# A change to a kernel

A Trainium2 kernel in raw Bass. Each change is traced through the code before it is run; then its result is given, and at the end why.

## The inputs

From the reference program:

~~~python
D_MODEL = 2048
BATCH = 1
SEQ = 256
DEPTH = 1
NUM_MIXERS = 2
EPS = 1e-6
ATT_HEAD_DIM = 64
ATT_Q_HEADS = D_MODEL // ATT_HEAD_DIM
ATT_KV_HEADS = ATT_Q_HEADS // 8
ATT_GROUP = ATT_Q_HEADS // ATT_KV_HEADS
WINDOW = 128
ATT_BLOCK = WINDOW
ROPE_THETA = 10000.0
QKV_WIDTH = (ATT_Q_HEADS + 2 * ATT_KV_HEADS) * ATT_HEAD_DIM
SSM_D_INNER = 2 * D_MODEL
SSM_HEAD_DIM = 64
SSM_HEADS = SSM_D_INNER // SSM_HEAD_DIM
SSM_GROUPS = 8
SSM_HEADS_PER_GROUP = SSM_HEADS // SSM_GROUPS
SSM_STATE = 128
SSM_CONV = 4
SSM_CHUNK = 256
SSM_CONV_DIM = SSM_D_INNER + 2 * SSM_GROUPS * SSM_STATE
SSM_IN_WIDTH = SSM_D_INNER + SSM_CONV_DIM + SSM_HEADS
SSM_NORM_GROUP = SSM_D_INNER // SSM_GROUPS
D_FF = -(-(8 * D_MODEL) // (3 * 256)) * 256
N_ATTN_LAYERS = (DEPTH + NUM_MIXERS - 1) // NUM_MIXERS
N_SSM_LAYERS = DEPTH // NUM_MIXERS
DEPTH_2 = 2
CHUNK = 64
N_A_LAYERS = DEPTH_2 // 2
N_B_LAYERS = DEPTH_2 - N_A_LAYERS
A_INNER = 2 * D_MODEL
A_HEADS = 8
A_DV = A_INNER // A_HEADS
def setup_inputs(seed=0):
    out = dict(first_inputs(seed))
    for name, value in second_inputs(seed + 1).items():
        if name != "x":
            out[name + "_2"] = value
    return out
def setup_inputs(seed=0):
    import zlib
    import numpy as np
    out = dict(_drawn_inputs(seed))
    spreads = {}
    factors = {'mixer_norm': 8.0,
     'ffn_norm': 5.032,
     'attn_q_norm': 8.0,
     'attn_k_norm': 8.0,
     'attn_sinks': 21.608,
     'g_post_2': 23.848,
     'a_conv_b_2': 64.0,
     'a_g_head_2': 31.608,
     'kv_ada_b_2': 17.595,
     'kv_g_2': 37.927,
     'ada_b_2': 6.431,
     'g_pre_2': 5.75,
     'a_conv_w_2': 3.17,
     'b_rel_2': 4.819}
    for name, (base, spread) in spreads.items():
        noise = np.random.default_rng([zlib.crc32(name.encode()), seed]).standard_normal(out[name].shape)
        drawn = base * np.exp(spread * noise) if base else spread * noise
        out[name] = jnp.asarray(drawn.astype(out[name].dtype))
    for name, factor in factors.items():
        out[name] = (out[name] * factor).astype(out[name].dtype)
    return out
~~~

## The kernel

This version passes the check below. Parts that the changes do not touch are left out, as marked.

~~~python
from contextlib import ExitStack
import numpy as np
import concourse.bass as bass
from concourse import mybir
F32 = mybir.dt.float32
F32R = mybir.dt.float32r
BF16 = mybir.dt.bfloat16
I32 = mybir.dt.int32
ALU = mybir.AluOpType
ACT = mybir.ActivationFunctionType
AX = mybir.AxisListType
D = 2048
EPS = 1e-6
# ... lines 14 to 25 left out
NROW = 208
VSH0, VSC0, VGT0, VSHK, VSCK, VSH1, VSC1, VGT1 = range(8)
COLS = {VSH0: 0, VSC0: 1, VSHK: 2, VSCK: 3, VSH1: 4, VSC1: 5}
FFN_GROUPS = [(0, 4), (4, 4), (8, 3)]
YT_ATT, YT_FFN, YT_MIX, YT_KV, YT_BAND = 0, (12, 20, 28), (34, 42), 50, 58
PAIRS = [(0, 0, 4), (1, 0, 2), (1, 2, 2)]
# ... lines 32 to 37 left out
        self.engine = engine
        self.met = {}
    def wait_ge(self, sem, value):
        if value > self.met.get(id(sem), 0):
            self.met[id(sem)] = value
            self.engine.wait_ge(sem, value)
# ... lines 44 to 55 left out
def ticks(n):
    for _ in range(n):
        yield
# ... lines 59 to 73 left out
        ks = list(range(2 * f0, 2 * (f0 + n)))
# ... lines 75 to 129 left out
        for i, (kind, what, _) in enumerate(stream):
# ... lines 131 to 139 left out
        self.lower = []
# ... lines 141 to 155 left out
def score(plan):
    at = {"g": 0, "chunk": 0, "rows": 0}
    def half(g, name, k, j, par, first, last, need, ts, end):
        return ("half", g, j, name, 2 * k + j, par, first and j == 0, last and j == 1, need, ts, end if j else None)
    def unit(name, k, par, first, last, need):
# ... lines 161 to 165 left out
        for j in range(2):
            yield half(g, name, k, j, par, first, last, need(2 * k + j, 1), (0, 1), "unit")
# ... lines 168 to 180 stand in the diff
    def pairs(ver):
        return lambda kt, t: ver + kt // 2 + 1
# ... lines 183 to 189 stand in the diff
        par = at["chunk"] % 2
        at["chunk"] += 1
        for k in range(k0, nk):
            yield from unit(name, k, par, k == 0, k == nk - 1, need)
            yield from after.get(k, ())
    def outproj(name, need, nk, out, cut=(), tail=2, after=({}, {}), split=None):
# ... lines 196 to 207 left out
        for c in (2, 3):
            par = at["chunk"] % 2
            if c == 3 and split:
                at["chunk"] += 1
                for k in range(nk - 4):
                    yield from unit(name, k, par, k == 0, False, need)
# ... lines 214 to 228 stand in the diff
        yield ("upper", g + 1)
# ... lines 230 to 301 stand in the diff
        return (at["chunk"] - 1) % 2, at["g"]
    yield ("turn", 0, 0, 0)
    after = {k: [("turn", 0, k + 1, 0)] for k in range(7)}
    after[2].append(("start", "rotary"))
    after[7] = [("square_in", 0)]
# ... lines 307 to 315 left out
    yield from outproj("Y", steps(YT_ATT), 8, "wo", cut=(4, 6), tail=1,
                       after=({1: turn[0:1], 3: turn[1:2], 5: turn[2:3], 7: turn[3:4]},
                              {2: turn[4:5], 5: turn[5:6]}))
    after = {1: [("stats", 1)] + turn[6:7], 2: turn[7:8]}
# ... lines 320 to 325 stand in the diff
            ends = [last()]
            yield ("start", "ffn", f0 + f, f, YT_FFN[gi], ends, free)
# ... lines 328 to 340 stand in the diff
            if c == 0:
                yield ("start", "mix", h, ends, free)
        if h % 4 == 3:
            yield from outproj("Y", pairs(YT_MIX[h // 4]), 8, "aout%d" % (h // 4), split=norm_3 if h == 7 else None)
            free = at["g"]
# ... lines 346 to 352 stand in the diff
        yield from chunk("Y")
        yield ("start", "values", j) + last()
    free = at["g"]
# ... lines 356 to 358 left out
        for _ in range(4 if j else 0):
# ... lines 360 to 364 left out
def attention_steps(qready, at):
    begun = []
    k = 0
    while len(begun) < 12 or k <= begun[-1] + STEP_END:
        P = len(begun)
        if P < 12 and (not begun or k >= begun[-1] + (5 if P < 10 else 4)) and (P // 3, PAIRS[P % 3][0]) in qready:
            begun.append(k)
        for P, k0 in enumerate(begun):
# ... lines 373 to 376 left out
def band_order(score, turn, pv, zready):
    for s in range(20):
# ... lines 379 to 384 left out
        if s % 4 == 0 and s < 16:
            score(s // 4)
# ... lines 387 to 398 stand in the diff
def turn_parts():
    parts, rest = [], TWO_PI
# ... lines 401 to 406 left out
def build(nc, A, out):
    ctx = ExitStack()
    with ctx:
        def sb(name, shape, dt=F32):
            return ctx.enter_context(nc.sbuf_tensor(name, shape, dt))
        def sem(name):
            return ctx.enter_context(nc.semaphore(name))
# ... lines 414 to 416 left out
        XTH = sb("XTH", [128, 16, 256], F32R)
        XTL = sb("XTL", [128, 16, 256], F32R)
        YTH = sb("YTH", [128, 16, 256], F32R)
        YTL = sb("YTL", [128, 16, 256], F32R)
        X = sb("X", [128, 2, 2048])
        YA = sb("YA", [128, 2, 2048])
        GG = sb("GG", [128, 2048])
        AR = sb("AR", [128, 8576])
        ident = sb("ident", [128, 128])
        ones = sb("ones", [128, 128], F32R)
        onesf = ones[:].bitcast(F32)
# ... lines 428 to 431 left out
        mods = sb("mods", [128, 6, 16])
# ... lines 433 to 438 left out
        PS = [ctx.enter_context(nc.psum_tensor(f"PS{i}", [128, 512], F32)) for i in range(8)]
        Gb = [[PS[0], PS[1]], [PS[2], PS[3]]]
        Tb = PS[4:8]
        TB = {}
        s_w = [sem(f"s_w{i}") for i in range(NW)]
        s_x = [sem(f"s_x{i}") for i in range(8)]
        s_gain = sem("s_gain")
        s_rx = [sem(f"s_rx{i}") for i in range(8)]
        s_cols, s_rows, s_pos, s_wg, s_z, s_out = (sem(f"s_{n}") for n in ("cols", "rows", "pos", "wg", "z", "out"))
        s_hi, s_lo, s_unit, s_ada, s_row, s_sum = (sem(f"s_{n}") for n in ("hi", "lo", "unit", "ada", "row", "sum"))
        s_crow, s_scr, s_vec = (sem(f"s_{n}") for n in ("crow", "scr", "vec"))
# ... lines 450 to 456 stand in the diff
        s_qr, s_q, s_qs, s_qt, s_sm, s_p = (sem(f"s_{n}") for n in ("qr", "q", "qs", "qt", "sm", "p"))
        s_pn, s_pt, s_pv = (sem(f"s_{n}") for n in ("pn", "pt", "pv"))
        s_add, s_sq, s_sg, s_mid, s_ya, s_post = (sem(f"s_{n}") for n in ("add", "sq", "sg", "mid", "ya", "post"))
        s_gate, s_gact, s_nsel, s_mix, s_mixa, s_mr = (sem(f"s_{n}")
                                                       for n in ("gate", "gact", "nsel", "mix", "mixa", "mr"))
        s_qc0, s_qc1, s_kq, s_v20, s_v21, s_z2 = (sem(f"s_{n}") for n in ("qc0", "qc1", "kq", "v20", "v21", "z2"))
        s_bs, s_bm, s_be, s_bt, s_bo = (sem(f"s_{n}") for n in ("bs", "bm", "be", "bt", "bo"))
        def ar(off, *shape):
            n = int(np.prod(shape))
            v = AR[:, off:off + n]
            if len(shape) == 1:
                return v
            names = "abcd"[:len(shape)]
            return v.rearrange(f"p ({' '.join(names)}) -> p {' '.join(names)}",
                               **{k: s for k, s in zip(names, shape)})
        stream = weights(A)
        plan = Plan(stream)
        ssx, ssy = st[:, 0:8], st[:, 8:16]
        rst, rtmp, red = st[:, 16:18], st[:, 18:20], st[:, 20:22]
        r2, r8 = st[:, 22:24], st[:, 24:26]
        spare = st[:, 28:32]
        XS = YA[:].rearrange("p t (a k) -> p (t a) k", k=256)
        xs = lambda k: XS[:, 2 * k:2 * k + 2].rearrange("p a k -> p (a k)")
        rows = ar(8368, NROW)
# ... lines 481 to 487 stand in the diff
        CGq, SGq, CGk, SGk = (ar(7616 + 128 * i, 2, 64) for i in range(4))
# ... lines 489 to 493 left out
        QS = ar(3072, 2, 512)
# ... lines 495 to 539 left out
        ZB = ar(6144, 4, 256)
# ... lines 541 to 548 stand in the diff
            gfree = [[None, None], [None, None]]
# ... lines 550 to 554 left out
            def take(key, counted=True):
                i = min((k for k in range(4) if not busy[k]), key=lambda k: since[k])
                busy[i] = True
                if freed[i]:
                    w.wait_ge(*freed[i])
                filled[i] += counted
                TB[key] = (i, filled[i])
                return Tb[i], s_tf[i]
            def give(key, sem, value):
                i = TB[key][0]
                busy[i] = False
                turn_no[0] += 1
                since[i] = turn_no[0]
                freed[i] = (sem, value)
            def four_turns(b, src, sem):
                for j in range(2):
                    for t in range(2):
                        i = e.transpose(b[:, 256 * j + 128 * t:256 * j + 128 * t + 128], src(j, t), ident[:])
                i.then_inc(sem, 1)
            def turn_x(n, k):
# ... lines 575 to 578 left out
                w.wait_ge(s_add, 2 * (k // 2) + 2)
# ... lines 580 to 595 stand in the diff
                for t in range(2):
                    b, full = take(("kd", t))
# ... lines 598 to 617 left out
            def attn_all():
                def score_(P):
                    g, (t, j0, n) = P // 3, PAIRS[P % 3]
                    k = 128 * (1 + t)
                    banks = [take(("s", P, a)) for a in range(2)]
# ... lines 623 to 671 left out
            def gates(_):
                b, full = take("gate")
# ... lines 674 to 691 stand in the diff
                    i = e.transpose(b[:, 16 * t:16 * t + 16], GS[:, 128 * t:128 * t + 128], ident[0:16, 0:16])
# ... lines 693 to 700 left out
                e.matmul(b[:, 8:16], onesf, glf[:, 0], start=True, stop=False)
# ... lines 702 to 708 stand in the diff
                    i = e.transpose(b[0:8, 128 * t:128 * t + 128], gc[:, t], ident[:])
# ... lines 710 to 841 left out
            def out(what, c, par, _, ts):
                for t in ts:
                    if what in ("aout0", "aout1", "bout"):
                        n = ("aout0", "aout1", "bout").index(what)
                        gfree[par][t] = (s_ya, 8 * n + 2 * c + t + 1)
                    else:
                        added[0] += 1
                        gfree[par][t] = (s_add, added[0])
# ... lines 850 to 909 left out
        def scalar_program(e):
            w = Waits(e)
            tasks = Tasks()
            def full(key):
                i, n = TB[key]
                w.wait_ge(s_tf[i], n)
                return Tb[i]
            def filled(key):
                return s_tf[TB[key][0]], TB[key][1]
            n_sq = [0]
            def square(src, sums):
                if n_sq[0]:
                    w.wait_ge(s_sq, n_sq[0])
                n_sq[0] += 1
                e.activation(SQ[:], src, ACT.Square, accum_out=sums).then_inc(s_sq, 1)
            def square_x(c, t):
                square(X[:, t, 512 * c:512 * c + 512], ssx[:, 4 * t + c:4 * t + c + 1])
            def halves_T(key, kts, scale, done):
                b = full(key)
                for j, kt in enumerate(kts):
                    i = e.activation(YTH[:, kt], b[:, 256 * j:256 * j + 256], ACT.Copy,
                                     scale=1.0 if scale is None else scale(kt))
                i.then_inc(s_yh, 1)
            def turn_x(n, k, g):
# ... lines 934 to 936 left out
                else:
                    b = full(("norm", n, k))
                    w.wait_ge(s_unit, g)
                w.wait_ge(s_gain, 16)
                g0 = (CM, CF)[n] + 2 * k
                for j in range(2):
                    i = e.activation(XTH[:, 2 * k + j], b[:, 256 * j:256 * j + 256], ACT.Copy,
# ... lines 944 to 970 stand in the diff
                    yield
                    w.wait_ge(s_a2, k + 1)
                    e.activation(XTH[:, 2 * k:2 * k + 2], A2[:, k % 2], ACT.Copy).then_inc(s_xh, 1)
# ... lines 974 to 1041 left out
            def ffn(f, slot, ver, ends, free):
# ... lines 1043 to 1046 left out
                for t in range(2):
                    e.activation(SGT[:, t], Gb[ends[0][0]][t][:, :], ACT.Silu, scale=rst[:, t:t + 1]).then_inc(s_sg, 1)
                yield from ticks(21)
                for half in range(2):
                    s = 4 * slot + 2 * half
# ... lines 1052 to 1065 stand in the diff
                e.activation(gt, gt2, ACT.Ln, bias=onesf[:, 0:1]).then_inc(s_gact, 1)
                yield from ticks(7)
                w.wait_ge(s_gate, 9)
                e.activation(thr, gt2, ACT.Exp, scale=-1.0).then_inc(s_gact, 1)
                yield
            def mix(h, ends, free):
                at = lambda k, hh=h: NMV * hh + MV[k]
                w.wait_ge(s_unit, ends[0][1])
# ... lines 1074 to 1152 left out
            def band(j, free, par, g):
# ... lines 1154 to 1174 left out
                for half in range(2):
                    s = 4 * j + 2 * half
                    w.wait_ge(s_unit, free)
# ... lines 1178 to 1186 stand in the diff
                    elif what != "aout0":
                        added[0] += 1
                        if what in ("wo", "down2"):
                            w.wait_ge(s_add, added[0])
                            square_x(c, t)
            def batch(g):
                for i in plan.batch[g]:
                    kind, what, _ = stream[i]
# ... lines 1195 to 1215 left out
            for what, *a in score(plan):
# ... lines 1217 to 1230 left out
                elif what == "raw":
                    raw(*a)
                elif what == "start":
# ... lines 1234 to 1240 stand in the diff
            w = Waits(e)
            tasks = Tasks()
            n_v = [0]
            def full(key):
                i, n = TB[key]
                w.wait_ge(s_tf[i], n)
                return Tb[i]
            def filled(key):
                return s_tf[TB[key][0]], TB[key][1]
            def step(i):
                n_v[0] += 1
                i.then_inc(s_v, 1)
            def settle():
                w.wait_ge(s_v, n_v[0])
            n_y = [0]
            def lows_Y(key, kts, scale):
# ... lines 1257 to 1259 left out
                for j, kt in enumerate(kts):
                    src, h = b[:, 256 * j:256 * j + 256], YTH[:, kt].bitcast(F32)
# ... lines 1262 to 1267 left out
            def mean(sums, n_sq):
                w.wait_ge(s_sq, n_sq)
# ... lines 1270 to 1272 left out
                e.tensor_scalar(rtmp, red, 1.0 / D, EPS, ALU.mult, ALU.add).then_inc(s_rm, 1)
            def mean_rows(what, t):
# ... lines 1275 to 1283 stand in the diff
                    w.wait_ge(s_x[k], 16)
                w.wait_ge(s_xh, 8 * n + k + 1)
                w.wait_ge(s_gain, 16)
                g0 = (CM, CF)[n] + 2 * k
                for j in range(2):
                    kt = 2 * k + j
                    i = e.scalar_tensor_tensor(out=XTL[:, kt], in0=b[:, 256 * j:256 * j + 256],
                                               scalar=cols[:, g0 + j:g0 + j + 1], in1=XTH[:, kt].bitcast(F32),
                                               op0=ALU.mult, op1=ALU.subtract)
                i.then_inc(s_xt, 1)
# ... lines 1294 to 1333 stand in the diff
                        i = e.tensor_scalar(A2[:, k % 2, j], RAW[k // 2][:, kt % 4],
                                            mods[:, COLS[VSC1], kt:kt + 1], mods[:, COLS[VSH1], kt:kt + 1],
                                            ALU.mult, ALU.add)
                    i.then_inc(s_a2, 1)
                    yield
                    yield
                    w.wait_ge(s_xh, 24 + k + 1)
# ... lines 1341 to 1495 left out
            def ffn(f, slot, ver, ends, free):
                yield from ticks(16)
                par, g = ends[1]
                for t in range(2):
                    w.wait_ge(s_sg, 2 * f + t + 1)
                    w.wait_ge(s_unit, g)
                    if f:
                        w.wait_ge(*filled(("mid", f - 1, 1)))
# ... lines 1504 to 1506 left out
                for half in range(2):
# ... lines 1508 to 1518 stand in the diff
                                rows[:, RG:RG + 16].unsqueeze(1).to_broadcast([128, 2, 16]),
                                ALU.add).then_inc(s_gate, 1)
                w.wait_ge(s_gate, 2)
                e.scalar_tensor_tensor(out=gt, in0=f, scalar=-1.0, in1=f, op0=ALU.mult,
                                       op1=ALU.min).then_inc(s_gate, 1)
                w.wait_ge(s_gact, 4)
                e.scalar_tensor_tensor(out=glf, in0=f, scalar=0.0, in1=gt, op0=ALU.min,
                                       op1=ALU.subtract).then_inc(s_gate, 1)
                yield from ticks(3)
                b = full("gate_sum")
                e.tensor_copy(gB, b[:, 0:16].rearrange("p (t c) -> p t c", t=2)).then_inc(s_gate, 1)
                w.wait_ge(s_gate, 5)
                e.tensor_tensor(gc, gat[:, :, 0:8], gB, ALU.subtract).then_inc(s_gate, 1)
                yield from ticks(2)
                b = full("gate_c")
                e.tensor_copy(SG[0:8, 0:256], b[0:8, 0:256]).then_inc(s_gate, 1)
                w.wait_ge(s_gate, 7)
                e.tensor_tensor_scan(MM, SG[0:8, 0:256], SG[0:8, 0:256], 0.0, ALU.max, ALU.max).then_inc(s_gate, 1)
                yield from ticks(2)
                b = full("gate_m")
                e.tensor_tensor(gt2, gB, b[:, 0:16].rearrange("p (t c) -> p t c", t=2), ALU.add).then_inc(s_gate, 1)
                yield
# ... lines 1541 to 1693 left out
            def out(what, c, par, g, ts):
                w.wait_ge(s_rows_t if ts == (0,) else s_unit, g)
                for t in ts:
                    y, x = (Q[:, t, 512 * c:512 * c + 512] for Q in (YA, X))
# ... lines 1698 to 1724 stand in the diff
                w.wait_ge(s_cols, 16)
# ... lines 1726 to 1728 left out
                e.tensor_tensor_reduce(W[:, s].rearrange("p k n -> p (k n)"), W[:, s].rearrange("p k n -> p (k n)"),
                                       SCR[h], 1.0, dst if h else cols[:, bias:bias + 1], ALU.mult, ALU.add,
                                       dst).then_inc(s_vec, 1)
# ... lines 1732 to 1795 left out
            for what, *a in score(plan):
# ... lines 1797 to 1820 left out
                elif what == "out":
# ... lines 1822 to 1827 stand in the diff
                         (nhalf[:], -0.5)):
# ... lines 1829 to 1833 left out
            select(ident[:], ALU.not_equal, 1.0, [[-1, 128]], 1).then_inc(s_const, 1)
# ... lines 1835 to 1838 left out
            e.tensor_copy(idb[:], ident[:]).then_inc(s_const, 1)
            w.wait_ge(s_const, N_CONST)
            def row_rstd(n):
                w.wait_ge(s_rm, n + 1)
                e.tensor_tensor(rst, rtmp, nhalf[:, 0:2], ALU.pow).then_inc(s_rst, 1)
# ... lines 1844 to 1854 stand in the diff
            def load_z(j):
# ... lines 1856 to 1863 left out
            row_rstd(1)
# ... lines 1865 to 1872 stand in the diff
            select(nsel, ALU.not_equal, -1.0, [[-1, 8], [0, 128]], 1).then_inc(s_nsel, 1)
# ... lines 1874 to 1887 stand in the diff
                    w.wait_ge(s_unit, a[0])
                    w.wait_ge(s_xt, 32)
                    load_z(0)
            for j in range(1, 4):
                w.wait_ge(s_bs, 4 * j)
# ... lines 1893 to 1899 stand in the diff
            for i, (kind, what, src) in enumerate(stream):
                if i == 0:
                    e.dma_start(cols[:, 0:32], A["cols"][:, 0:32]).then_inc(s_gain, 16)
                if 10 <= i < 18:
                    q = i - 10
                    cs = slice(256 * q, 256 * q + 256)
                    e.dma_start(X[:, :, cs], xd[:, :, cs]).then_inc(s_rx[q], 16)
# ... lines 1907 to 1952 left out
def kernel(**inputs):
    import concourse.bacc as bacc
    from concourse.bass_utils import run_bass_kernel_spmd as run
    I = {k: np.asarray(v) for k, v in inputs.items()}
# ... lines 1957 to 1966 left out
    rows = np.concatenate([I["attn_q_norm"][0], I["attn_k_norm"][0], invf, I["attn_sinks"][0], I["a_gate_b_2"][0]])
# ... lines 1968 to 1996 left out
~~~

## The check

Each version is built for the chip and then run in the instruction-level simulator with its race detector on. The run must end, and the outputs must be finite and agree with the reference within bounds. A version can fail by a data race, a semaphore race, a deadlock, NaN or inf, wrong values, a read of memory that it has not written, or a refusal by the build. The simulator fills memory that was never written with NaN and refuses most reads of bytes that still belong to an earlier tile. The race detector takes semaphore waits and drains, with what follows from them, as order. Queue order serves between TensorE's matmuls and transposes, except in the row-tile case below; on another engine it does not order a compute instruction's write after an earlier compute instruction's read, whatever the distance. It also counts as data races, when nothing orders them, two engines on one PSUM bank and 32-partition quadrant, reads included; two matmuls from different row tiles of one tiling mode into one bank and quadrant; and two Pool instructions in which different Q7 cores both read or both write the same 16 partitions, the cores being counted from each operand's start partition. A wait on an engine's compute instruction covers its earlier compute instructions. Most reads of SBUF or PSUM bytes last written under another tensor's name are refused, padding included.

## Change 1, to the kernel above

~~~diff
--- before.py
+++ after.py
@@ -168,13 +168,15 @@
             if j == 1:
                 at["g"] += 1
             yield ("tick",)
-    def rows(name, ks, par, nk, need, t, after={}):
+    def rows(name, ks, par, nk, need, t, after={}, mid={}):
         for n, k in enumerate(ks):
             g = at["g"] + n
             yield ("slot" if t == 0 and n == 0 else "ready", g)
             end = "unit" if t else "rows" if k == nk - 1 else None
             for j in range(2):
                 yield half(g, name, k, j, par, k == 0, k == nk - 1, need(2 * k + j, t), (t,), end)
+                if j == 0:
+                    yield from mid.get(n, ())
             yield ("tick",)
             yield from after.get(n, ())
         at["g"] += 4 * t
@@ -183,7 +185,7 @@
     def steps(ver):
         return lambda kt, t: ver + 3 * (kt // 4) + 2 + kt // 2 % 2
     def banks(ver):
-        return lambda kt, t: ver + NTH[4 * t + kt // 4]
+        return lambda kt, t: ver + (POS[4 * t + kt // 4] if kt < 8 else kt // 2 + 1)
     def done(kt, t):
         return 0
     def chunk(name, need=done, nk=8, after={}, k0=0):
@@ -214,15 +216,11 @@
                 at["rows"] += 1
                 yield from rows(name, range(nk - 4, nk), par, nk, need, 0)
                 yield ("out", out, c, par, at["rows"], (0,))
-                yield from split(lambda after={}: rows(name, range(nk - 4, nk), par, nk, need, 1, after),
+                yield from split(lambda **at_: rows(name, range(nk - 4, nk), par, nk, need, 1, **at_),
                                  lambda: ("out", out, c, par, at["g"], (1,)))
             else:
                 yield from chunk(name, need, nk, after[c - 2])
                 yield ("out", out, c, par, at["g"], (0, 1))
-    def bank(n, i):
-        raw = [("raw", i)] if n == 3 else []
-        return ([("turned", n, i)] + (raw if i >= 4 else []) + [("shifted", n, i), ("upper_T", n, i)]
-                + (raw if i < 4 else []) + [("lower_T", n, i)])
     def norm_2(second_rows, second_out):
         g = at["g"]
         yield ("mean_x", 2, 0)
@@ -230,72 +228,81 @@
         yield ("upper", g + 2)
         yield ("scaled", 2, 0)
         yield ("scaled", 2, 1)
+        yield from second_rows(mid={2: [("turned", 2, 0)]}, after={2: [("turned", 2, 1)]})
+        yield ("shifted", 2, 0)
+        yield ("upper_T", 2, 0)
         yield ("lower", g + 1)
-        yield from second_rows({2: [("turned", 2, 0), ("turned", 2, 1)]})
-        for i in (0, 1):
-            yield ("shifted", 2, i)
-            yield ("upper_T", 2, i)
         yield ("lower_T", 2, 0)
+        yield ("shifted", 2, 1)
+        yield ("upper_T", 2, 1)
+        yield ("upper", g + 3)
+        yield ("lower", g + 2)
         yield second_out()
-        yield ("lower", g + 2)
-        yield ("upper", g + 3)
         yield ("lower_T", 2, 1)
+        yield ("lower", g + 3)
         yield ("mean_x", 2, 1)
-        yield ("lower", g + 3)
-        for i in (4, 5, 2, 6, 3, 7):
-            yield ("scaled", 2, i)
-        yield from first_rows("X", 2, banks(16), 2)
+        yield from first_rows("X", 2, banks(16))
     def norm_3(second_rows, second_out):
         g = at["g"]
         yield ("mean_y", 0, 0)
         yield ("upper", g + 1)
-        yield ("upper", g + 2)
+        yield ("gated", 0, 0, None)
         for c in range(4):
             yield ("post", 0, 0, c)
         yield from second_rows()
+        yield ("mean_x", 3, 0)
+        yield ("upper", g + 2)
         yield second_out()
-        yield ("mean_x", 3, 0)
+        yield ("scaled", 3, 0)
+        yield ("warm", 12)
+        yield ("turned", 3, 0)
+        yield ("lower", g + 1)
         yield ("mean_y", 0, 1)
-        yield ("upper", g + 3)
-        yield ("scaled", 3, 0)
-        yield ("scaled", 3, 1)
-        yield ("warm", 14)
-        yield ("turned", 3, 0)
-        yield ("turned", 3, 1)
-        yield ("lower", g + 1)
+        yield ("gated", 0, 1, None)
         yield ("shifted", 3, 0)
         yield ("upper_T", 3, 0)
+        yield ("scaled", 3, 1)
+        yield ("turned", 3, 1)
+        yield ("lower_T", 3, 0)
+        yield ("upper", g + 3)
+        yield ("lower", g + 2)
         yield ("post", 0, 1, 0)
-        yield ("post", 0, 1, 1)
-        yield ("lower_T", 3, 0)
-        yield ("lower", g + 2)
         yield ("shifted", 3, 1)
         yield ("upper_T", 3, 1)
+        yield ("post", 0, 1, 1)
+        yield ("lower_T", 3, 1)
+        yield ("lower", g + 3)
         yield ("post", 0, 1, 2)
         yield ("post", 0, 1, 3)
-        yield ("lower_T", 3, 1)
-        yield ("lower", g + 3)
         yield ("mean_x", 3, 1)
-        yield ("raw", 0)
-        yield ("raw", 1)
-        for i in (4, 5, 2, 6, 3, 7):
-            yield ("scaled", 3, i)
-        yield from first_rows("Y", 3, banks(YT_KV), 2)
-    def first_rows(name, n, need, turn_at):
-        late = [bank(n, i) for i in range(8)]
+        yield from first_rows("Y", 3, banks(YT_KV))
+    def first_rows(name, n, need):
         g = at["g"]
         par = at["chunk"] % 2
-        yield from rows(name, range(4), par, 8, need, 0, {turn_at: late[4], 3: late[5]})
+        raw = lambda *o: [("raw", i) for i in o] if n == 3 else []
         fill = [[("upper", g + x), ("lower", g + x)] for x in range(4)]
-        yield from rows(name, range(4), par, 8, need, 1, {0: late[2], 1: late[6] + fill[1], 2: late[3] + fill[2],
-                                                          3: late[7] + fill[3]})
+        begin = [("start", "gates", g)] if n == 2 else []
+        yield from rows(name, range(4), par, 8, need, 0, mid={3: [("turned", n, 4)]}, after={
+            0: [("scaled", n, 4), ("scaled", n, 5)],
+            3: [("turned", n, 5), ("shifted", n, 4), ("upper_T", n, 4), ("scaled", n, 2), ("lower_T", n, 4)]
+            + raw(0, 1) + [("shifted", n, 5), ("upper_T", n, 5), ("scaled", n, 6), ("lower_T", n, 5)] + begin})
+        yield from rows(name, range(4), par, 8, need, 1, after={
+            0: fill[1] + raw(4, 5) + [("scaled", n, 3), ("scaled", n, 7), ("turned", n, 12)],
+            1: fill[2] + later(n, 12), 2: fill[3] + [("turned", n, 13)], 3: later(n, 13) + [("turned", n, 14)]})
+    def later(n, i):
+        return [("shifted", n, i), ("upper_T", n, i), ("lower_T", n, i)] + ([("raw", i)] if n == 3 else [])
+    def rest(name, n, need):
+        return chunk(name, need, k0=4, after={4: later(n, 14) + [("turned", n, 15)], 5: later(n, 15)})
     def last_rows(second_rows, second_out):
+        par = last()[0]
         yield ("mean_y", 1, 0)
+        yield ("gated", 1, 0, par)
         for c in range(4):
             yield ("post", 1, 0, c)
         yield from second_rows()
         yield second_out()
         yield ("mean_y", 1, 1)
+        yield ("gated", 1, 1, par)
         for c in range(4):
             yield ("post", 1, 1, c)
     def last():
@@ -320,6 +327,8 @@
     need = pairs(8)
     for gi, (f0, n) in enumerate(FFN_GROUPS):
         free = at["g"]
+        if gi == 2:
+            yield ("gate_w", free)
         for f in range(n):
             yield from chunk("X", need, after=after)
             need, after = done, {}
@@ -328,13 +337,12 @@
             yield from chunk("X")
             ends.append(last())
         yield from outproj("Y", pairs(YT_FFN[gi]), 2 * n, "down%d" % gi, split=norm_2 if gi == 2 else None)
-    yield ("start", "gates", at["g"])
     free = at["g"]
     for h in range(8):
         ends = []
         for c in range(4):
             if h == 0 and c == 0:
-                yield from chunk("X", banks(16), k0=4)
+                yield from rest("X", 2, banks(16))
             else:
                 yield from chunk("X")
             ends.append(last())
@@ -346,7 +354,7 @@
     yield ("start", "second")
     for j in range(4):
         if j == 0:
-            yield from chunk("Y", banks(YT_KV), k0=4)
+            yield from rest("Y", 3, banks(YT_KV))
         else:
             yield from chunk("Y")
         yield ("start", "keys", j) + last()
@@ -387,12 +395,15 @@
         yield
     pv(3)
 STAT = {k: i + 1 for i, k in enumerate([0, 1, (2, 0), (2, 1), ("y0", 0), (3, 0), ("y0", 1), (3, 1), ("y1", 0), ("y1", 1)])}
-SQUARES = {(2, 0): 19, (2, 1): 20, ("y0", 0): 27, (3, 0): 31, ("y0", 1): 32, (3, 1): 36, ("y1", 0): 43, ("y1", 1): 44}
+SQUARES = {(2, 0): 19, (2, 1): 20, ("y0", 0): 27, (3, 0): 30, ("y0", 1): 31, (3, 1): 35, ("y1", 0): 42, ("y1", 1): 43}
 ORDER = (0, 1, 4, 5, 2, 6, 3, 7)
 NTH = {i: n + 1 for n, i in enumerate(ORDER)}
-ON_ACT = [(2, 0), (2, 2), (2, 3), (3, 0), (3, 2), (3, 3)]
-AT_ACT = {x: n + 1 for n, x in enumerate((n, i) for n in (2, 3) for i in ORDER if (n, i) in ON_ACT)}
-AT_DVE = {x: n + 1 for n, x in enumerate((n, i) for n in (2, 3) for i in ORDER if (n, i) not in ON_ACT)}
+POS = {i: n + 1 for n, i in enumerate((0, 1, 4, 5, 12, 13, 14, 15))}
+BY_ACT = {(2, 0): 2, (2, 1): 4, (2, 4): 2, (2, 5): 4, (2, 12): 2, (2, 13): 2, (2, 14): 2, (2, 15): 2,
+          (3, 0): 4, (3, 1): 4, (3, 4): 2, (3, 5): 4, (3, 12): 2, (3, 13): 0, (3, 14): 2, (3, 15): 0}
+KTS = {i: 4 if i < 8 else 2 for i in POS}
+AT_ACT = {x: n + 1 for n, x in enumerate(x for x in BY_ACT if BY_ACT[x])}
+AT_DVE = {x: n + 1 for n, x in enumerate(x for x in BY_ACT if BY_ACT[x] < KTS[x[1]])}
 N_CONST = 10
 TWO_PI = 2.0 * np.pi
 MAGIC = 1.5 * 2.0 ** 23
@@ -450,7 +461,7 @@
         s_tf = [sem(f"s_tf{i}") for i in range(4)]
         s_const, s_rm, s_rst, s_v = (sem(f"s_{n}") for n in ("const", "rm", "rst", "v"))
         s_xh, s_xt, s_yh, s_yt = (sem(f"s_{n}") for n in ("xh", "xt", "yh", "yt"))
-        s_ats, s_atv, s_raw, s_a2, s_rows_t, s_gg = (sem(f"s_{n}") for n in ("ats", "atv", "raw", "a2", "rows_t", "gg"))
+        s_ats, s_atv, s_raw, s_a2, s_rows_t = (sem(f"s_{n}") for n in ("ats", "atv", "raw", "a2", "rows_t"))
         s_xn = sem("s_xn")
         s_rr, s_sin, s_rot, s_sc = (sem(f"s_{n}") for n in ("rr", "sin", "rot", "sc"))
         s_hsq, s_hm, s_hr, s_v1, s_kd, s_k = (sem(f"s_{n}") for n in ("hsq", "hm", "hr", "v1", "kd", "k"))
@@ -481,7 +492,7 @@
         posi = AR[:, 4418:4420].bitcast(I32)
         SCR = [acc.rearrange("p a k -> p (a k)"), ZG.rearrange("p a k -> p (a k)")]
         XN = ar(0, 4, 2, 512)
-        AT = ar(4096, 4, 4, 128)
+        AT = ar(4096, 4, 512)
         A2 = ar(6144, 2, 2, 256)
         RAW = [v.rearrange("p (a k) -> p a k", k=256) for v in (GG[:, 0:1024], GG[:, 1024:2048],
                                                                 ZG.rearrange("p a k -> p (a k)"), ar(7168, 1024))]
@@ -541,8 +552,23 @@
         SSb = [ar(7168, 384), AR[:, 7552:7936]]
         PT2 = [ar(7936, 384), cols[:, 0:384]]
         sm2 = st[:, 32:160].rearrange("p (a b) -> p a b", a=16)
-        def shift_done(n, i):
-            return (s_ats, AT_ACT[n, i]) if (n, i) in ON_ACT else (s_atv, AT_DVE[n, i])
+        def banks_of(n, i):
+            a = BY_ACT[n, i]
+            cuts_ = [0, a, KTS[i]] if 0 < a < KTS[i] else [0, KTS[i]]
+            return [(("norm", n, i, x), range(x, y)) for x, y in zip(cuts_, cuts_[1:])]
+        def pieces(n, i, b, xs_):
+            s, m = (POS[i] - 1) % 4, 512 // KTS[i]
+            sc, sh = (COLS[VSC0], COLS[VSH0]) if n == 2 else (COLS[VSCK], COLS[VSHK])
+            k0 = 4 * (i % 4) if i < 8 else 2 * (i - 8)
+            return [(b[:, m * (x - xs_[0]):m * (x - xs_[0]) + m], AT[:, s, m * x:m * x + m],
+                     mods[:, sc, k0 + x:k0 + x + 1], mods[:, sh, k0 + x:k0 + x + 1]) for x in xs_]
+        def operand(T, i):
+            if i < 8:
+                t, c = i // 4, i % 4
+                return T[:, 4 * c:4 * c + 4, 128 * t:128 * t + 128]
+            return T[:, 2 * (i - 8):2 * (i - 8) + 2]
+        def shifted_of(i):
+            return AT[:, (POS[i] - 1) % 4].rearrange("p (a k) -> p a k", a=KTS[i])
         def tensor_program(e):
             w = Waits(e)
             tasks = Tasks()
@@ -580,16 +606,24 @@
                 four_turns(b, lambda j, t: X[:, t, 256 * k + 128 * j:256 * k + 128 * j + 128], full)
                 give(("norm", n, k), s_xt, 8 * n + k + 1)
             def turned(n, i):
-                t, c = i // 4, i % 4
-                b, full = take(("norm", n, i))
-                w.wait_ge(s_xn, 8 * (n - 2) + NTH[i])
-                for x in range(4):
-                    o = e.transpose(b[:, 128 * x:128 * x + 128], XN[:, c, t, 128 * x:128 * x + 128], ident[:])
-                o.then_inc(full, 1)
-                if n == 2:
-                    give(("norm", n, i), *shift_done(n, i))
-                else:
-                    give(("norm", n, i), s_raw, NTH[i])
+                t, c = (i // 4, i % 4) if i < 8 else (1, (i - 8) // 2)
+                w.wait_ge(s_xn, 8 * (n - 2) + NTH[4 * t + c])
+                for key, xs_ in banks_of(n, i):
+                    b, full = take(key)
+                    for m, x in enumerate(xs_):
+                        if i < 8:
+                            o = e.transpose(b[:, 128 * m:128 * m + 128], XN[:, c, t, 128 * x:128 * x + 128], ident[:])
+                            continue
+                        f = 256 * (i % 2) + 128 * x
+                        for r in range(2):
+                            o = e.transpose(b[:, 256 * m + 128 * r:256 * m + 128 * r + 128], XN[:, c, r, f:f + 128],
+                                            ident[:])
+                    o.then_inc(full, 1)
+                for key, _ in banks_of(n, i):
+                    if n == 2:
+                        give(key, s_xh, 16 + POS[i])
+                    else:
+                        give(key, s_raw, POS[i])
             def kv(par, g):
                 gfree[par] = [(s_v1, 1), (s_v1, 2)]
                 yield from ticks(16)
@@ -674,18 +708,18 @@
                 w.wait_ge(s_gact, 1)
                 w.wait_ge(s_gate, 1)
                 for k in range(8):
-                    w.wait_ge(s_xt, 16 + NTH[4 + k // 2])
+                    w.wait_ge(s_xt, 16 + (POS[4 + k // 2] if k < 4 else POS[8 + k]))
                     for kt in (2 * k, 2 * k + 1):
                         o, a = b[0:16, 0:256], XTH[:, kt]
                         e.matmul(o, WGH[:, kt], a, start=(kt == 0), stop=False)
                         e.matmul(o, WGL[:, kt], a, start=False, stop=False)
                         i = e.matmul(o, WGH[:, kt], XTL[:, kt], start=False, stop=(kt == 15))
                     if k < 7:
-                        yield
+                        yield from ticks(1 if k < 4 else 2)
                 i.then_inc(full, 1)
                 yield
                 give("gate", s_gact, 2)
-                yield from ticks(2)
+                yield
                 b, full = take("gate_t")
                 w.wait_ge(s_gact, 2)
                 for t in range(2):
@@ -702,7 +736,7 @@
                 e.matmul(b[:, 8:16], Ut, glf[:, 1], start=False, stop=True).then_inc(full, 1)
                 yield
                 give("gate_sum", s_gate, 5)
-                yield from ticks(2)
+                yield
                 b, full = take("gate_c")
                 w.wait_ge(s_gate, 6)
                 for t in range(2):
@@ -944,27 +978,36 @@
                                      scale=cols[:, g0 + j:g0 + j + 1])
                 i.then_inc(s_xh, 1)
             def shifted(n, i):
-                if (n, i) not in ON_ACT:
+                if not BY_ACT[n, i]:
                     return
-                b = full(("norm", n, i))
+                key, xs_ = banks_of(n, i)[0]
+                b = full(key)
                 w.wait_ge(s_sum, 2 if n == 2 else 4)
-                sc, sh = (COLS[VSC0], COLS[VSH0]) if n == 2 else (COLS[VSCK], COLS[VSHK])
-                for x in range(4):
-                    kt = 4 * i + x
-                    o = e.activation(AT[:, i, x], b[:, 128 * x:128 * x + 128], ACT.Identity,
-                                     scale=mods[:, sc, kt:kt + 1], bias=mods[:, sh, kt:kt + 1])
+                if POS[i] > 4:
+                    w.wait_ge(*((s_xt, 16 + POS[i] - 4) if n == 2 else (s_yt, YT_KV + POS[i] - 4)))
+                for src, dst, scale, shift in pieces(n, i, b, xs_):
+                    o = e.activation(dst, src, ACT.Identity, scale=scale, bias=shift)
                 o.then_inc(s_ats, 1)
             def raw(i):
-                t, c = i // 4, i % 4
-                b = full(("norm", 3, i))
                 w.wait_ge(s_sum, 6)
-                e.activation(RAW[c][:, :, 128 * t:128 * t + 128], b[:, :].rearrange("p (a k) -> p a k", a=4),
-                             ACT.Copy).then_inc(s_raw, 1)
+                if i < 8:
+                    t, c = i // 4, i % 4
+                    dst = RAW[c][:, :, 128 * t:128 * t + 128]
+                else:
+                    dst = RAW[(i - 8) // 2][:, 2 * (i % 2):2 * (i % 2) + 2]
+                m = 512 // KTS[i]
+                for key, xs_ in banks_of(3, i):
+                    b = full(key)
+                    o = e.activation(dst[:, xs_[0]:xs_[-1] + 1],
+                                     b[:, 0:m * len(xs_)].rearrange("p (a k) -> p a k", k=m), ACT.Copy)
+                o.then_inc(s_raw, 1)
             def upper_T(n, i):
-                t, c = i // 4, i % 4
-                w.wait_ge(*shift_done(n, i))
+                if (n, i) in AT_ACT:
+                    w.wait_ge(s_ats, AT_ACT[n, i])
+                if (n, i) in AT_DVE:
+                    w.wait_ge(s_atv, AT_DVE[n, i])
                 Y, done = (XTH, s_xh) if n == 2 else (YTH, s_yh)
-                e.activation(Y[:, 4 * c:4 * c + 4, 128 * t:128 * t + 128], AT[:, c], ACT.Copy).then_inc(done, 1)
+                e.activation(operand(Y, i), shifted_of(i), ACT.Copy).then_inc(done, 1)
             def second():
                 yield from ticks(6)
                 for k in range(8):
@@ -1052,14 +1095,15 @@
                     w.wait_ge(s_unit, free)
                     halves_T(("mid", f, half), (s, s + 1), None, None)
                     yield
-            def gates(g):
+            def gate_w(g):
                 w.wait_ge(s_wg, 16)
                 w.wait_ge(s_unit, g)
                 e.activation(WGH, WGF, ACT.Copy).then_inc(s_gact, 1)
-                yield from ticks(8)
+            def gates(_):
+                yield from ticks(11)
                 b = full("gate")
                 e.activation(GS, b[0:16, 0:256], ACT.Copy).then_inc(s_gact, 1)
-                yield from ticks(3)
+                yield from ticks(2)
                 w.wait_ge(s_gate, 3)
                 e.activation(gt2, gt, ACT.Exp).then_inc(s_gact, 1)
                 w.wait_ge(s_gact, 3)
@@ -1178,9 +1222,12 @@
                     halves_T(("bT", j, half), (s, s + 1), None, None)
                     yield
             added = [0]
-            def out(what, c, par, _, ts):
+            def out(what, c, par, g, ts):
                 for t in ts:
-                    if what in ("aout1", "bout"):
+                    if what == "bout" and c == 3:
+                        w.wait_ge(s_rows_t if ts == (0,) else s_unit, g)
+                        square(Gb[par][t][:, :], ssy[:, 4 * t + c:4 * t + c + 1])
+                    elif what in ("aout1", "bout"):
                         n = ("aout0", "aout1", "bout").index(what)
                         w.wait_ge(s_ya, 8 * n + 2 * c + t + 1)
                         square(YA[:, t, 512 * c:512 * c + 512], ssy[:, 4 * t + c:4 * t + c + 1])
@@ -1234,7 +1281,9 @@
                     tasks.start(kinds[a[0]](*a[1:]))
                 elif what == "out":
                     out(*a)
-                elif what == "post" and a[0] == 0:
+                elif what == "gate_w":
+                    gate_w(a[0])
+                elif what == "post" and a[0] == 0 and a[1:] != [0, 3]:
                     w.wait_ge(s_post, 4 * a[1] + a[2] + 1)
                     square_x(a[2], a[1])
         def vector_program(e):
@@ -1275,9 +1324,8 @@
                 sums = ssx if what in (2, 3) else ssy
                 w.wait_ge(s_sq, SQUARES[what, t])
                 settle()
-                step(e.tensor_reduce(red[:, t:t + 1], sums[:, 4 * t:4 * t + 4], AX.X, ALU.add))
-                settle()
-                e.tensor_scalar(rtmp[:, t:t + 1], red[:, t:t + 1], 1.0 / D, EPS, ALU.mult, ALU.add).then_inc(s_rm, 1)
+                e.tensor_tensor_reduce(spare, sums[:, 4 * t:4 * t + 4], onesf[:, 0:4], 1.0 / D, EPS, ALU.mult, ALU.add,
+                                       rtmp[:, t:t + 1]).then_inc(s_rm, 1)
             def turn_x(n, k, _):
                 b = Tb[TB["norm", n, k][0]] if n else xs(k)
                 if n == 0:
@@ -1294,40 +1342,34 @@
             def scaled(n, i):
                 t, c = i // 4, i % 4
                 w.wait_ge(s_rst, STAT[n, t])
+                settle()
                 e.tensor_scalar(XN[:, c, t], X[:, t, 512 * c:512 * c + 512], rst[:, t:t + 1], None,
                                 ALU.mult).then_inc(s_xn, 1)
             def shifted(n, i):
-                if (n, i) in ON_ACT:
+                if (n, i) not in AT_DVE:
                     return
-                t, c = i // 4, i % 4
-                if n == 2 or t == 0:
-                    b = full(("norm", n, i))[:, :].rearrange("p (a k) -> p a k", a=4)
-                else:
-                    w.wait_ge(s_raw, NTH[i])
-                    b = RAW[c][:, :, 128:256]
+                key, xs_ = banks_of(n, i)[-1]
+                b = full(key)
                 w.wait_ge(s_sum, 2 if n == 2 else 4)
-                if t:
-                    w.wait_ge(*((s_xt, 16 + NTH[c]) if n == 2 else (s_yt, YT_KV + NTH[c])))
-                sc, sh = (COLS[VSC0], COLS[VSH0]) if n == 2 else (COLS[VSCK], COLS[VSHK])
-                for x in range(4):
-                    kt = 4 * c + x
-                    o = e.tensor_scalar(AT[:, c, x], b[:, x], mods[:, sc, kt:kt + 1],
-                                        mods[:, sh, kt:kt + 1], ALU.mult, ALU.add)
+                if POS[i] > 4:
+                    w.wait_ge(*((s_xt, 16 + POS[i] - 4) if n == 2 else (s_yt, YT_KV + POS[i] - 4)))
+                for src, dst, scale, shift in pieces(n, i, b, xs_):
+                    o = e.tensor_scalar(dst, src, scale, shift, ALU.mult, ALU.add)
                 o.then_inc(s_atv, 1)
             def lower_T(n, i):
-                t, c = i // 4, i % 4
-                at = (slice(None), slice(4 * c, 4 * c + 4), slice(128 * t, 128 * t + 128))
                 if n == 2:
-                    w.wait_ge(s_xh, 16 + NTH[i])
-                    e.tensor_tensor(XTL[at], AT[:, c], XTH[at].bitcast(F32), ALU.subtract).then_inc(s_xt, 1)
+                    w.wait_ge(s_xh, 16 + POS[i])
+                    e.tensor_tensor(operand(XTL, i), shifted_of(i), operand(XTH, i).bitcast(F32),
+                                    ALU.subtract).then_inc(s_xt, 1)
                 else:
                     n_y[0] += 1
                     w.wait_ge(s_yh, n_y[0])
-                    e.tensor_tensor(YTL[at], AT[:, c], YTH[at].bitcast(F32), ALU.subtract).then_inc(s_yt, 1)
+                    e.tensor_tensor(operand(YTL, i), shifted_of(i), operand(YTH, i).bitcast(F32),
+                                    ALU.subtract).then_inc(s_yt, 1)
             def second():
                 yield from ticks(6)
                 for k in range(8):
-                    w.wait_ge(s_raw, NTH[4 + k // 2])
+                    w.wait_ge(s_raw, POS[4 + k // 2] if k < 4 else POS[8 + k])
                     w.wait_ge(s_sum, 6)
                     for j in range(2):
                         kt = 2 * k + j
@@ -1508,11 +1550,12 @@
                     s = 4 * slot + 2 * half
                     lows_Y(("mid", f, half), (s, s + 1), None)
                     yield
-            def gates(g):
+            def gate_w(g):
                 w.wait_ge(s_gact, 1)
                 w.wait_ge(s_unit, g)
                 e.tensor_tensor(WGL, WGF, WGH.bitcast(F32), ALU.subtract).then_inc(s_gate, 1)
-                yield from ticks(11)
+            def gates(_):
+                yield from ticks(13)
                 b = full("gate_t")
                 f = gat[:, :, 8:16]
                 e.tensor_tensor(gat, b[:, 0:32].rearrange("p (t c) -> p t c", t=2),
@@ -1698,27 +1741,33 @@
                     p = Gb[par][t][:, :]
                     if what == "aout1":
                         e.tensor_tensor(y, y, p, ALU.add).then_inc(s_ya, 1)
+                    elif what == "bout" and c == 3:
+                        continue
                     elif what in ("aout0", "bout"):
                         e.tensor_copy(y, p).then_inc(s_ya, 1)
                     else:
                         e.tensor_tensor(x, x, p, ALU.add).then_inc(s_add, 1)
                 if what not in ("aout1", "bout") or c == 3:
                     return
-                n_sq, n_row = (20, 0) if what == "aout1" else (36, 4)
+                n_sq, n_row = (20, 0) if what == "aout1" else (35, 4)
                 for t in range(2):
                     y = YA[:, t, 512 * c:512 * c + 512]
                     w.wait_ge(s_sq, n_sq + 2 * c + t + 1)
                     w.wait_ge(s_row, n_row + c + 1)
                     step(e.tensor_tensor(y, y, GG[:, 512 * c:512 * c + 512], ALU.mult))
+            def gated(p, t, par):
+                y = YA[:, t, 1536:2048]
+                w.wait_ge(s_row, 4 * p + 4)
+                step(e.tensor_tensor(y, Gb[par][t][:, :] if p else y, GG[:, 1536:2048], ALU.mult))
             def post(p, t, c):
                 w.wait_ge(s_rst, STAT["y%d" % p, t])
-                if c == 3:
-                    w.wait_ge(s_gg, 2 * p + t + 1)
-                else:
-                    settle()
+                settle()
                 y, x = YA[:, t, 512 * c:512 * c + 512], X[:, t, 512 * c:512 * c + 512]
                 e.scalar_tensor_tensor(out=x, in0=y, scalar=rst[:, t:t + 1], in1=x, op0=ALU.mult,
                                        op1=ALU.add).then_inc(s_post, 1)
+                if (p, t, c) == (0, 0, 3):
+                    w.wait_ge(s_post, 4)
+                    step(e.tensor_tensor_reduce(XN[:, 3, 1], x, x, 1.0, 0.0, ALU.mult, ALU.add, ssx[:, 3:4]))
             def vector(v, m, h, n, s):
                 dst = mods[:, COLS[v], m:m + 1]
                 bias = (CB + 16 * (v if v < 2 else v - 3) if v not in (VSHK, VSCK) else CKB + 16 * (v - VSHK)) + m
@@ -1822,6 +1871,10 @@
                     out(*a)
                 elif what == "post":
                     post(*a)
+                elif what == "gated":
+                    gated(*a)
+                elif what == "gate_w":
+                    gate_w(a[0])
         def gpsimd_program(e):
             w = Waits(e)
             for t, v in ((ident[:], 0.0), (onesf, 1.0), (mrow[:], 0.0), (mcT[:], 0.0),
@@ -1844,11 +1897,6 @@
             def rows_rstd(what, t):
                 w.wait_ge(s_rm, STAT[what, t])
                 e.tensor_tensor(rst[:, t:t + 1], rtmp[:, t:t + 1], nhalf[:, 0:1], ALU.pow).then_inc(s_rst, 1)
-            def gated(p, t):
-                y = YA[:, t, 1536:2048]
-                w.wait_ge(s_sq, SQUARES["y%d" % p, t])
-                w.wait_ge(s_row, 4 * p + 4)
-                e.tensor_tensor(y, y, GG[:, 1536:2048], ALU.mult).then_inc(s_gg, 1)
             def head_rstd(n, u, number):
                 w.wait_ge(s_hm, number + 1)
                 e.tensor_tensor(sm(u, 2, n), sm(u, 1, n), nhalf[:, 0:n], ALU.pow).then_inc(s_hr, 1)
@@ -1865,8 +1913,6 @@
             w.wait_ge(s_lo, plan.fold_slot[VGT0, 3] + 1)
             for h in range(2):
                 e.dma_start(SCR[h], A["crow"][h].to_broadcast([128, 1024])).then_inc(s_crow, 16)
-            rows_rstd(2, 0)
-            rows_rstd(2, 1)
             e.dma_start(AR[:, 6144:6400], A["agate"]).then_inc(s_wg, 16)
             e.memset(nsel, 0.0).then_inc(s_nsel, 1)
             w.wait_ge(s_nsel, 1)
@@ -1874,14 +1920,14 @@
             e.memset(Ut, 1.0).then_inc(s_nsel, 1)
             w.wait_ge(s_nsel, 3)
             select(Ut, ALU.is_ge, 0.0, [[1, 128]], -1).then_inc(s_nsel, 1)
+            rows_rstd(2, 0)
+            rows_rstd(2, 1)
             for h in range(8):
                 w.wait_ge(s_mix, NMV * h + MV["q2"])
                 e.tensor_tensor(hd[:, h, 10:12], hd[:, h, 8:10], nhalf[:, 0:2], ALU.pow).then_inc(s_mr, 1)
             rows_rstd("y0", 0)
-            gated(0, 0)
             rows_rstd(3, 0)
             rows_rstd("y0", 1)
-            gated(0, 1)
             rows_rstd(3, 1)
             for what, *a in score(plan):
                 if what == "band_begin":
@@ -1893,7 +1939,6 @@
                 load_z(j)
             for t in range(2):
                 rows_rstd("y1", t)
-                gated(1, t)
         def sync_program(e):
             w = Waits(e)
             xd = A["x"][0].rearrange("(t p) d -> p t d", p=128)
~~~

### Trace

1. Hunks in order.
- `rows` gains `mid`; `banks` uses `POS`; `bank()` removed.
- `norm_2`, `norm_3`, `first_rows`, `later`, `rest`, `last_rows` reordered; new events `gated`, `gate_w`; `gates` starts inside `first_rows`.
- `SQUARES` lowered by one from (3,0); new `POS`, `BY_ACT`, `KTS`, `AT_ACT`, `AT_DVE`.
- `s_gg` removed; `AT` becomes 4×512, same bytes.
- `turned`: one or two PSUM banks per item, released on `s_xh` or `s_raw`.
- TensorE `gates`: `s_xt` waits, ticks.
- ScalarE `shifted`, `raw`, `upper_T`, `gate_w`; `out` squares `Gb` directly for bout c=3; `square_x(3,0)` dropped.
- VectorE `mean_rows` fused into `tensor_tensor_reduce`; `scaled` settles; `shifted`, `lower_T`, `second`, `gate_w`, `out`, `gated`, `post`.
- Pool: `rows_rstd(2,*)` moved after `agate` load and selects; `gated` removed.

2. Square counts. (2,1)=20. aout1 c=0..2 gives 21..26, c=3 t=0 gives 27. Posts (0,0,0..2) give 28..30, matching (3,0)=30. `second_out` gives 31. Posts (0,1,0..3) give 32..35. bout gives 36..41, then 42, 43. `n_sq` 35+2c+t+1 = 36..41. All constants agree.

3. `ssx[:,3:4]` is now written by a `step` in `post(0,0,3)`; `mean_rows(3,0)` calls `settle()` before reading it. Its dummy output `XN[:,3,1]` is overwritten by `scaled(3,7)`, which begins with `settle()`. The reduce reads `x` after `w.wait_ge(s_post, 4)`.

4. Fused mean. By the argument order of the existing call in `vector` (out, in0, in1, scale, seed, op0, op1, accumulator), the result is EPS + sum/D. `onesf` is an fp32 SBUF view written by the Pool constants. `spare` is rewritten by each call; between two calls VectorE waits on `s_rst` (`scaled` or `post`), and Pool raised it after `s_rm`, which orders the writes. y0,1 follows (3,0) with `scaled(3,0)` between; (3,1) follows `post(0,1,*)`.

5. Banks, n=2, four `Tb`. Item 0 takes two (A,B), item 1 one (C); `give` runs at once, so `take` waits on `freed`. turned 4 takes D and A: waits `s_xh`≥17, raised by upper_T(2,0), which precedes it. turned 5 takes B (17). 12 takes C (18) and D (19); 13 takes A (19), B (20); 14 waits 21; 15 waits 22, and later(13) precedes. Each release precedes its waiter in score order. upper_T waits on both `s_ats` and `s_atv`, so `s_xh` covers both readers. The extra "gate" bank changes the rotation but not this backward-only pattern.

6. Banks, n=3, released on `s_raw`. Item 0 takes A (release 1), item 1 B (2), item 4 C and D (3), item 5 A, waiting `s_raw`≥1. `raw(0)` stands later in the score than turned 5. Does this deadlock? ScalarE before raw(0) runs shifted(3,4), upper_T(3,4); these need turned 4 and VectorE shifted(3,4), none behind turned 5. raw(0) reads A under `full` count of item 0, then shifted(3,5) waits for the next count. No cycle. raw(0) also waits `s_sum`≥6, whose producer is left out.

7. turned(3,12) takes B (2) and C (3): `raw(4,5)` precedes, counts 3, 4. raw order 0,1,4,5,12,13,14,15 equals `POS`. 13 takes D (3); 14 takes A (4) and B (5, raw 12 done); 15 takes C (5).

8. Two engines on one bank? For split items ScalarE reads bank [0], VectorE bank [-1]. `raw` reads both on ScalarE. raw(4) comes after upper_T(3,4), which waited `s_atv`. raw(12), raw(14) likewise. For (3,13), (3,15) VectorE reads the single bank; upper_T waits `s_atv` and raw follows it on ScalarE. Reads are ordered, as the Trainium skill's page "PSUM — Partial Sum Buffer" requires for read against read.

9. `AT` slot reuse: POS 5..8 wait `s_xt`≥16+POS−4, the lower_T of the previous holder, which itself waited `s_xh`. For n=3, `YT_KV`+POS−4; versions 50+1..8 end at `YT_BAND`=58. First use in n=3 overlaps AR 4096..6144 scratch of `mix`; shifted(3,0) on ScalarE follows turned, which follows all aout1 rows; those lines are left out.

10. `banks`: kt<8 uses POS[4t+kt//4]: 1,2 for t=0, 3,4 for t=1. kt=8 gives 5 = POS[12]; kt=14 gives 8. In `rest`, unit 4 needs 12, unit 5 needs 13, unit 6 needs 14 (after k=4), unit 7 needs 15 (after k=5, turned after k=4). `s_xn`: item 12, c=2, NTH[6]=6; scaled order 0,1,4,5,2,6,3,7 matches. Item 14, c=3, NTH[7]=8.

11. bout c=3 on `Gb`. ScalarE squares `Gb[par][t]` after the rows semaphore for t=0 and after `s_unit` for t=1. VectorE `gated(1,t,par)` reads the same bank after `mean_y`, which waits `s_sq`≥42 or 43. `par = last()[0]` is evaluated after `at["chunk"] += 1`, giving the current parity. `gfree` for this chunk names `s_ya` 23, 24, no longer raised; a wait occurs only on a later write to `Gb`, and second rows write t=1 under the earlier chunk's entry. TensorE `out` for t=0 sets only t=0. No printed later use.

12. `gated(0,t)` in place on `YA[:,t,1536:]`: reads the aout1 add; the square waited `s_ya`, `mean_y` waited `s_sq`. That also orders the write after ScalarE's read. `post` settles before reading. For p=1 the write to `YA` follows post(0,t,3)'s read through `s_post` and `s_sq`.

13. `GG` hazard: RAW[0], RAW[1] are `GG`. raw(0) writes GG[0:1024] after upper_T(3,4), descending from scaled(3,4), `s_rst` of (3,1), posts and `gated(0,1)` settled. RAW[1] covers GG[1536:2048], last read by gated(0,1); `post(0,1,0)` settles it. Ordered.

14. `agate` DMA into AR[6144:6400] lost the two `rows_rstd(2,*)` waits before it. It now follows only `w.wait_ge(s_lo, plan.fold_slot[VGT0,3]+1)` and earlier Pool waits. Earlier tenants of those bytes (attention or ffn scratch, lines 489–539) are left out, as are the locations of `nsel`, `Ut`, `WGH`, `WGL`. `gate_w` writes at the start of FFN group 2 behind `s_unit`≥free. If the DMA is late, ScalarE stalls at `s_wg` before down1's evacuation; whether the `s_lo` fold slot lies before that point is in `Plan`, not printed.

15. `gates` timing. Started after the t=0 rows; TensorE waits at k: `s_xt` 16+3,3,4,4, then 21, 22, 23, 24. With a first step at start or the next tick, k=0..3 fall in the four t=1 ticks; k=4 needs lower_T(12), after tick 1; k=5 two ticks later, k=6 needs 14 (after unit 4), k=7 needs 15 (after unit 5). Spacing of two ticks places k=6 in unit 6. The group ends about step 13; ScalarE reads "gate" after 11 ticks plus one, with `TB` filled earlier and no TensorE dependence on it meanwhile apart from weight splits, whose lead is unseen. `s_gact` and `s_gate` counts keep their order.

16. Weighing. No printed line shows a certain fault. Counts, bank rotation and same-engine hazards close. The riskiest new access is VectorE reading `Gb[par][t]` in `gated`, closed by `w.wait_ge(s_sq, SQUARES[what, t])` in `mean_rows`. Open risks are the earlier `agate` load and the gate tick alignment, both decided in omitted lines. A pass is expected.

Verdict before the run: it passes the check (chance of passing: 66 in 100).

### Result

The version passed the check. It also gave the right result on a Trainium2 chip.

## Why change 1 passed

A near version failed with a data race:

~~~text
PsumBankConflict: PSUM bank conflict (core 0): DVE READ(PS5) and the earlier Activation READ(PS5) both use PSUM bank 5, partitions 0-31, and nothing orders them: the earlier instruction is Activation instruction #588 and engine DVE is only synchronized with Activation instructions through #585.
Prior Instruction I-16601 : ACT Activation wait:S[s_sum]>=2 out=[dt.float32@AR_set+4096:[[8576, 128], [1, 128]]] in=[dt.float32@PS5_set:[[512, 128], [1, 128]], dt.float32@mods_set:[[96, 128], [1, 1]], dt.float32@mods_set+16:[[96, 128], [1, 1]], 0] func=ActivationFunctionType.Identity 
[cut]
~~~

From that version to this one (the hunks that bear on the fault; 9 others are left out):

~~~diff
--- before.py
+++ after.py
@@ -550,10 +553,14 @@
         PT2 = [ar(7936, 384), cols[:, 0:384]]
         sm2 = st[:, 32:160].rearrange("p (a b) -> p a b", a=16)
-        def pieces(n, i, b):
+        def banks_of(n, i):
+            a = BY_ACT[n, i]
+            cuts_ = [0, a, KTS[i]] if 0 < a < KTS[i] else [0, KTS[i]]
+            return [(("norm", n, i, x), range(x, y)) for x, y in zip(cuts_, cuts_[1:])]
+        def pieces(n, i, b, xs_):
             s, m = (POS[i] - 1) % 4, 512 // KTS[i]
             sc, sh = (COLS[VSC0], COLS[VSH0]) if n == 2 else (COLS[VSCK], COLS[VSHK])
             k0 = 4 * (i % 4) if i < 8 else 2 * (i - 8)
-            return [(b[:, m * x:m * x + m], AT[:, s, m * x:m * x + m], mods[:, sc, k0 + x:k0 + x + 1],
-                     mods[:, sh, k0 + x:k0 + x + 1]) for x in range(KTS[i])]
+            return [(b[:, m * (x - xs_[0]):m * (x - xs_[0]) + m], AT[:, s, m * x:m * x + m],
+                     mods[:, sc, k0 + x:k0 + x + 1], mods[:, sh, k0 + x:k0 + x + 1]) for x in xs_]
         def operand(T, i):
             if i < 8:
@@ -600,19 +607,22 @@
                 give(("norm", n, k), s_xt, 8 * n + k + 1)
             def turned(n, i):
-                b, full = take(("norm", n, i))
-                if i < 8:
-                    t, c = i // 4, i % 4
-                    w.wait_ge(s_xn, 8 * (n - 2) + NTH[i])
-                    for x in range(4):
-                        o = e.transpose(b[:, 128 * x:128 * x + 128], XN[:, c, t, 128 * x:128 * x + 128], ident[:])
+                t, c = (i // 4, i % 4) if i < 8 else (1, (i - 8) // 2)
+                w.wait_ge(s_xn, 8 * (n - 2) + NTH[4 * t + c])
+                for key, xs_ in banks_of(n, i):
+                    b, full = take(key)
+                    for m, x in enumerate(xs_):
+                        if i < 8:
+                            o = e.transpose(b[:, 128 * m:128 * m + 128], XN[:, c, t, 128 * x:128 * x + 128], ident[:])
+                            continue
+                        f = 256 * (i % 2) + 128 * x
+                        for r in range(2):
+                            o = e.transpose(b[:, 256 * m + 128 * r:256 * m + 128 * r + 128], XN[:, c, r, f:f + 128],
+                                            ident[:])
                     o.then_inc(full, 1)
-                else:
-                    c, f = (i - 8) // 2, 256 * (i % 2)
-                    w.wait_ge(s_xn, 8 * (n - 2) + NTH[4 + c])
-                    four_turns(b, lambda j, t: XN[:, c, t, f + 128 * j:f + 128 * j + 128], full)
-                if n == 2:
-                    give(("norm", n, i), s_xh, 16 + POS[i])
-                else:
-                    give(("norm", n, i), s_raw, POS[i])
+                for key, _ in banks_of(n, i):
+                    if n == 2:
+                        give(key, s_xh, 16 + POS[i])
+                    else:
+                        give(key, s_raw, POS[i])
             def kv(par, g):
                 gfree[par] = [(s_v1, 1), (s_v1, 2)]
@@ -969,13 +979,15 @@
                 i.then_inc(s_xh, 1)
             def shifted(n, i):
-                b = full(("norm", n, i))
+                if not BY_ACT[n, i]:
+                    return
+                key, xs_ = banks_of(n, i)[0]
+                b = full(key)
                 w.wait_ge(s_sum, 2 if n == 2 else 4)
                 if POS[i] > 4:
                     w.wait_ge(*((s_xt, 16 + POS[i] - 4) if n == 2 else (s_yt, YT_KV + POS[i] - 4)))
-                for src, dst, scale, shift in pieces(n, i, b)[:BY_ACT[n, i]]:
+                for src, dst, scale, shift in pieces(n, i, b, xs_):
                     o = e.activation(dst, src, ACT.Identity, scale=scale, bias=shift)
                 o.then_inc(s_ats, 1)
             def raw(i):
-                b = full(("norm", 3, i))
                 w.wait_ge(s_sum, 6)
                 if i < 8:
@@ -1331,9 +1349,10 @@
                 if (n, i) not in AT_DVE:
                     return
-                b = full(("norm", n, i))
+                key, xs_ = banks_of(n, i)[-1]
+                b = full(key)
                 w.wait_ge(s_sum, 2 if n == 2 else 4)
                 if POS[i] > 4:
                     w.wait_ge(*((s_xt, 16 + POS[i] - 4) if n == 2 else (s_yt, YT_KV + POS[i] - 4)))
-                for src, dst, scale, shift in pieces(n, i, b)[BY_ACT[n, i]:]:
+                for src, dst, scale, shift in pieces(n, i, b, xs_):
                     o = e.tensor_scalar(dst, src, scale, shift, ALU.mult, ALU.add)
                 o.then_inc(s_atv, 1)
~~~

The weakest place is the shared reading of transposed items. `BY_ACT` splits (2,0), (2,4) and (3,4) between ScalarE and VectorE. The Trainium skill's page "PSUM — Partial Sum Buffer" states that two engines on one bank and quadrant collide, read against read and at disjoint columns included. The check counts this as a race.

The near version took one bank, `take(("norm", n, i))`. ScalarE read `pieces(n, i, b)[:BY_ACT[n, i]]` and VectorE read the rest. Both waited on the same `full` count and on `s_sum`, and neither waited on the other.

The message identifies the ScalarE side. `s_sum`>=2 means n=2, and `AR_set+4096` with 128 columns is slot 0, piece 0 of `AT`. That is item (2,0), in PS5. The VectorE side is not printed; it is likely `shifted(2,0)`.

Here `cuts_ = [0, a, KTS[i]] if 0 < a < KTS[i]` gives each engine its own key. `turned` takes both keys before any `give`, so `busy` forces two different banks. ScalarE reads `banks_of(n, i)[0]` and VectorE reads `[-1]`.

`raw` reads VectorE's bank later, after `upper_T` has passed `w.wait_ge(s_atv, AT_DVE[n, i])` on ScalarE.

The trace in hindsight. Step 8 decided it: one bank per engine.

`KTS` is 2 for items 12 to 15, so `0 < 2 < 2`, or `0 < 0 < 2` for (3,13) and (3,15), fails and each takes one bank.
- Step 5, "12 takes C (18) and D (19)", "15 waits 22": false. Without "gate" the waits are 18, 19, 19, 20; with it held, 19, 19, 20, 21.
- Step 7, "takes B (2) and C (3)": false. 12 takes B (2), 13 C (3), 14 D (3), 15 A (4).
- Step 8, "raw(12), raw(14) likewise": false. VectorE does not read those banks.
- Step 14, "before down1's evacuation": false. `gate_w` is yielded at the start of group 2, after the `out` events of down1 that the outproj of group 1 yields, and ScalarE's `out` only counts for down1.
- Step 15, "about step 13": false. With one tick after each of k=0 to 3 and two after each of k=4 to 6, k=7 ends the group in step 11.

Steps 6, 9, 11, 14 and 15 leaned on left-out lines, step 4 on an inferred argument order. The pass clears these for the checker, the `agate` load and gate ticks included.

To carry over. When a change splits the evacuation of one PSUM result between ScalarE and VectorE, check for each item that the two engines read different banks or that one waits on the other. Evaluate the split condition with the real table values to know which items are split.
